# A change to a kernel

A Trainium2 kernel in raw Bass. Each change is traced through the code before it is run; then its result is given, and at the end why.

## The inputs

From the reference program:

~~~python
D_MODEL = 1024
BATCH = 1
SEQ = 256
DEPTH = 4
N_MIXERS = 3
HEAD_DIM = 64
RMS_EPS = 1e-6
NSA_HEADS = 16
NSA_GROUPS = 4
NSA_REP = NSA_HEADS // NSA_GROUPS
NSA_KV = NSA_GROUPS * HEAD_DIM
CMP_BLOCK = 32
CMP_STRIDE = 16
CMP_HIDDEN = 256
SLC_BLOCK = 64
SLC_TOPK = 16
WINDOW = 512
WIN_QBLOCK = 128
NSA_Q_CHUNK = 64
NSA_IN = NSA_HEADS * HEAD_DIM + 6 * NSA_KV + 3 * NSA_HEADS
NSA_SPLITS = [NSA_HEADS * HEAD_DIM + i * NSA_KV for i in range(7)]
MOBA_HEADS = 16
MOBA_BLOCK = 256
MOBA_TOPK = 3
MOBA_Q_CHUNK = 32
CONV_WIDTH = 3
D_FF = -(-8 * D_MODEL // (3 * 256)) * 256
DEPTH_2 = 2
GRID_W = 64
CTX_LEN = 256
Q_BLOCK = 128
ROPE_THETA = 10000.0
LN_EPS = 1e-5
D_FF_2 = 4 * D_MODEL
MLA_HEADS = 8
MLA_Q_RANK = 512
MLA_KV_RANK = 256
MLA_NOPE = 128
MLA_ROPE = 64
MLA_V = 128
NA_HEADS = 16
NA_HEAD_DIM = D_MODEL // NA_HEADS
NA_WIN_ROWS = 8
NA_WIN_COLS = 16
GQA_HEAD_DIM = 128
GQA_Q_HEADS = D_MODEL // GQA_HEAD_DIM
GQA_KV_HEADS = GQA_Q_HEADS // 4
def setup_inputs(seed=0):
    out = dict(first_inputs(seed))
    for name, value in second_inputs(seed + 1).items():
        if name != "x":
            out[name + "_2"] = value
    return out
def setup_inputs(seed=0):
    import zlib
    import numpy as np
    out = dict(_drawn_inputs(seed))
    spreads = {}
    factors = {'norm_final': 3.011,
     'nsa_cmp_pos_k': 6.396,
     'mla_q_norm_2': 8.0,
     'mla_kv_norm_2': 8.0,
     'na_b_qkv_2': 8.0,
     'na_rpb_2': 8.0}
    for name, (base, spread) in spreads.items():
        noise = np.random.default_rng([zlib.crc32(name.encode()), seed]).standard_normal(out[name].shape)
        drawn = base * np.exp(spread * noise) if base else spread * noise
        out[name] = __import__('jax').numpy.asarray(drawn.astype(out[name].dtype))
    for name, factor in factors.items():
        out[name] = (out[name] * factor).astype(out[name].dtype)
    return out
~~~

## The kernel

This version passes the check below. Parts that the changes do not touch are left out, as marked.

~~~python
from contextlib import ExitStack
import concourse.bass as bass
from concourse import mybir
from concourse.alu_op_type import AluOpType as ALU
import numpy as np
ACT = mybir.ActivationFunctionType
F32 = mybir.dt.float32
F32R = mybir.dt.float32r
AX_X = mybir.AxisListType.X
P = 128
D = 1024
S = 256
KD = D // P
HD = 64
GROUPS, REP, HEADS = 4, 4, 16
# ... lines 16 to 32 left out
LAT = slice(S, 2 * S)
HALF_TURN = [i ^ 16 for i in range(32)]
CTX = slice(0, S)
ALL = slice(0, 2 * S)
# ... lines 37 to 40 left out
PROGRAM = [("nsa", 0), ("ffn", 0), ("moba", 0), ("ffn", 1), ("conv", 0), ("ffn", 2), ("nsa", 1), ("ffn", 3),
           ("enter", 0), ("mla", 0), ("mlp", 0), ("na", 0), ("mlp", 1)]
WIDTHS = {
    "nsa": [UC] * 13 + [SMALL_UNIT] + [UC] * 5,
# ... lines 45 to 68 left out
            stage, arg, j = units[u + 1]
            many = int(j in ADA_AT.get(stage, ()))
            if stage == "mlp":
                many = ADA_MLP[arg][j]
            for _ in range(many):
                stream.append(("ada", ada))
                ada += 1
    return stream, ada
STREAM, ADA_UNITS = _stream()
NSA_FREED = range(2, 11)
GATE_UNITS = [n for n, (stage, j) in enumerate((stage, j) for stage, _ in PROGRAM for j in range(len(WIDTHS[stage])))
              if stage == "nsa" and j == 13]
HALF_FREED = [n for n, (stage, j) in enumerate((stage, j) for stage, _ in PROGRAM for j in range(len(WIDTHS[stage])))
              if stage == "nsa" and j in NSA_FREED]
STREAM_WIDTHS = [UNIT_WIDTHS[n] if kind == "weights" else D for kind, n in STREAM]
assert ADA_UNITS == MOD_TILES
SMALL = {}
_at = 0
for _name, _width in [
    ("norm_mix", 4 * KD), ("rms_eps", 1), ("ident", P), ("ones", P), ("norm_ffn", 4 * KD), ("norm_final", KD), ("ada_b", MOD_TILES),
    ("ln1_g", 2 * KD), ("ln1_b", 2 * KD), ("ln2_g", 2 * KD), ("ln2_b", 2 * KD), ("q_norm", QR), ("kv_norm", KR),
    ("na_bq", KD), ("na_bk", KD), ("conv_w", 3 * KD), ("pos", 2 * 2 * CMP_BLOCK // 2), ("ln_eps", 1),
    ("zero", 1), ("valid", 2), ("cmp_mask", 2 * CS), ("causal", 2 * P),
    ("cos", S), ("sin", S),
]:
    SMALL[_name] = slice(_at, _at + _width)
# ... lines 95 to 100 stand in the diff
    return "AD"[j % 2] if quarter < 3 else None
FIRST_SMALL = slice(0, SMALL["ones"].stop)
REST_SMALL = slice(SMALL["ones"].stop, N_SMALL)
class Counts:
    def __init__(self):
        self.n = {"unit": 0, "ada": 0, "A": 0, "D": 0, "E": 0, "mid": 0, "hid": 0, "relu": 0, "res": 0}
    def next(self, name):
        self.n[name] += 1
        return self.n[name] - 1
def halves(width):
    cut = -(-width // (2 * P)) * P
    return slice(0, cut), slice(cut, width)
def quarters(u):
    c = halves(UNIT_WIDTHS[u])[0]
    return slice(0, c.stop // 2), slice(c.stop // 2, c.stop)
def program(nc, weights, small, x_t, c_rows, ctx_t, na_bias, na_bv, out_t):
    with ExitStack() as ctx:
        def sem(name):
            return ctx.enter_context(nc.semaphore(name))
        def sb(name, shape, dt=F32):
            return ctx.enter_context(nc.sbuf_tensor(name, shape, dt))
        w_hi = sb("w_hi", [P, SLOTS, UC], F32R)
        w_lo_at = nc.sbuf_base
        w_lo = sb("w_lo", [P, SLOTS, UC], F32R)
        w_raw = nc.alloc_sbuf_tensor_at("w_raw", [P, SLOTS, UC], F32, offset=w_lo_at)
        X = sb("X", [P, KD, 2 * S])
# ... lines 127 to 163 left out
        q_sb, k_sb = qk[:, 0:KD], qk[:, KD:2 * KD]
        sq_sum = p_ring[:, 0, 0:S]
        ln_sum, ln_sq = p_ring[:, 2, :], p_ring[:, 1, :]
        y_acc = q_sb
        k_hi, k_lo = qk_r[:, 0:KD], qk_r[:, KD:2 * KD]
        na_q_hi, na_q_lo = qk_r[:, 0:KD, CTX], qk_r[:, 0:KD, LAT]
        na_k_hi = [h[:, c:c + 2 * S] for h in (hid_hi, hid_lo) for c in (6 * 2 * S, 7 * 2 * S, 10 * 2 * S)]
        na_k_hi += [t_ring_r[:, j, :] for j in range(2)]
        ps = ctx.enter_context(nc.psum_tensor("ps", [P, 8, 512], F32))
        BANK = {"A": 0, "D": 2, "E": 4}
        products = ps[:, 5:7, :].rearrange("p a (b n) -> p (a b) n", n=S)
        STAT = 7
        MLA_S, MLA_T, MLA_O = (0, 1, 3, 7), (4, 5), (2, 6)
        PAIR_S, PAIR_T, PAIR_O = ((0, 1), (6, 7)), (4, 5), (2, 3)
        MOBA_S, MOBA_T, MOBA_O = (6, 7), (4, 5), (2, 3)
        CMP_BANK = 7
        WARM_BANK = 6
        still = pe_sb[:, 4, :]
        CMP_SUM = (5, 6)
        MEAN, TOK, SPREAD = 4, 5, 6
        STREAM_BANKS = [(4, 5, 5), (7, 6, 6)]
        def col(name, i=0, n=1):
            return sm[:, SMALL[name].start + i:SMALL[name].start + i + n]
        ident, ones = col("ident", 0, P), col("ones", 0, P)
        warm = sem("warm")
        small_loaded, rest_loaded, x_loaded = sem("small_loaded"), sem("rest_loaded"), [sem(f"x_loaded{i}") for i in range(3)]
# ... lines 190 to 196 stand in the diff
        ada_sum, c_late_ready = sem("ada_sum"), sem("c_late_ready")
        res_sq, res_acc, sum_done = sem("res_sq"), sem("res_acc"), sem("sum_done")
        std_ready = sem("std_ready")
        ln = {e: sem(f"ln_{e}") for e in ("pair", "shift", "squared", "added", "summed", "mean", "totals", "var", "std",
                                          "recip", "spread")}
        recip_ready, spread_done = sem("recip_ready"), sem("spread_done")
        centered, x_norm = sem("centered"), sem("x_norm")
        normed, norm_hi, operand = sem("normed"), sem("norm_hi"), sem("operand")
        hid_f, hid_h, hid_ready = sem("hid_f"), sem("hid_h"), sem("hid_ready")
        low_copied, gate_scaled, silu_done = sem("low_copied"), sem("gate_scaled"), sem("silu_done")
        dve_step, act_step = sem("dve_step"), sem("act_step")
        att = {n: {e: sem(f"{n}_{e}") for e in ("s_ready", "s_taken", "exp_done", "p_ready", "t_ready",
# ... lines 209 to 216 stand in the diff
        low = {e: sem(f"low_{e}") for e in ("squared", "totals", "std", "recip", "spread")}
        low_high = {e: sem(f"low_high_{e}") for e in ("q", "k", "pe")}
        low_split = {e: sem(f"low_split_{e}") for e in ("q", "k", "pe")}
        na_high = {e: sem(f"na_high_{e}") for e in "qk"}
        na_split = {e: sem(f"na_split_{e}") for e in "qk"}
        bias_loaded = [sem(f"bias_loaded{i}") for i in range(4)]
        plain_high, plain_ready, rows_ready = sem("plain_high"), sem("plain_ready"), sem("rows_ready")
        plain_scaled, plain_relu = sem("plain_scaled"), sem("plain_relu")
        bv_loaded, stored, x_final, x_shared = sem("bv_loaded"), sem("stored"), sem("x_final"), sem("x_shared")
        def wait(eng, s, n):
            if n > 0:
                eng.wait_ge(s, n)
        def raw(u, c):
            return w_raw[:, u % SLOTS, c]
        gate_at = 2 * GROUPS * CS * 2 + 2 * 2 * GROUPS * P
        gate_both = hid_lo[:, gate_at:gate_at + KD * 6 * HEADS].rearrange("p (k x c) -> p k x c", x=2, c=3 * HEADS)
        def split_parts(u, j):
            c = halves(UNIT_WIDTHS[u])[j]
            if u in GATE_UNITS and j == 1:
                return gate_both[:, :, 0, :], gate_both[:, :, 1, :], raw(u, c).rearrange("p (k c) -> p k c", c=3 * HEADS)
            return w_hi[:, u % SLOTS, c], w_lo[:, u % SLOTS, c], raw(u, c)
        def unit(cnt, rings, banks=None):
            u, made = cnt.next("unit"), []
            for j, ring in enumerate(rings):
                p = cnt.next(ring)
                last = j == len(rings) - 1
# ... lines 243 to 373 left out
        c_act = [X[:, KD // 2 * j:KD // 2 * (j + 1), CTX] for j in range(2)]
# ... lines 375 to 382 left out
        LOW_RANK = (QR, KR)
# ... lines 384 to 387 left out
        mean_row = p_ring[:, 2, LAT]
# ... lines 389 to 401 left out
        block = ctx.enter_context(nc.Block())
        @block.sync
        def _(sp):
            def load(at):
                kind, n = STREAM[at]
                width = STREAM_WIDTHS[at]
                src = weights[:, at * UC:at * UC + width]
                if kind == "ada":
                    wait(sp, ada_sum, 4 + 2 * (n - 1))
                    if n == ADA_EARLY:
                        sp.wait_ge(att["mla0"]["o_ready"], MLA_H)
                    if n == MOD_LAST:
                        sp.wait_ge(att["na0"]["s_taken"], len(ITEMS["na0"]))
                    sp.dma_start(ada_w[:, n % 2, 0:width], src).then_inc(ada_landed[n % 2], 16)
                else:
                    for h, c in enumerate(halves(width)):
                        if h == 0 and n - SLOTS in HALF_FREED:
                            sp.wait_ge(half_free, HALF_FREED.index(n - SLOTS) + 1)
                        else:
                            wait(sp, unit_done, n - SLOTS + 1)
                        sp.dma_start(raw(n, c), src[:, c]).then_inc(landed[n % SLOTS][h], 16)
            load(0)
            x_rows = x_t.rearrange("(k p) t -> p k t", p=P)
            for h, tiles in enumerate((slice(0, 2), slice(2, 4), slice(4, KD))):
                sp.dma_start(X[:, tiles, LAT], x_rows[:, tiles]).then_inc(x_loaded[h], 16)
            for at in range(1, len(STREAM)):
                load(at)
            out = out_t.rearrange("(k p) t -> p k t", p=P)
            for h in range(4):
                tiles = slice(2 * h, 2 * h + 2)
                sp.wait_ge(x_final, min(tiles.stop, END_SHARED))
                wait(sp, x_shared, tiles.stop - END_SHARED)
                sp.dma_start(out[:, tiles, :], X[:, tiles, LAT]).then_inc(stored, 16)
            sp.wait_ge(stored, 64)
        @block.tensor
        def _(pe):
            cnt = Counts()
            n = dict(tile=0, hid=0, ln=0, chain=0, squares=0, res=0, recip=0, unit=None, fresh=None)
# ... lines 440 to 494 left out
            def fm_unit(rings, xs, tile_at=None, each=False, between=None):
                u, made = start_unit(rings)
                T = xs[0][0].shape[-1]
# ... lines 498 to 510 left out
                for j, (bank, p, (ready, _)) in enumerate(made):
# ... lines 512 to 514 left out
                    if j and u in HALF_FREED:
                        first = fm_tile(ps[:, bank, 0:T], u % SLOTS, len(xs), xs[0], True, False)
                        first.then_inc(half_free, 1)
# ... lines 518 to 568 left out
            def out_units(src, tile_ready, between=None, begun=0, many=4, first="D"):
                for i in range(begun, many):
                    fm_unit(2 * ("D" if i else first), src, None if i else lambda k: pe.wait_ge(tile_ready, k + 1), i == 0,
                            between if i == 1 else None)
# ... lines 573 to 575 left out
            def layer_mean(c, bank):
                pe.wait_ge(ln["summed"], n["chain"])
                mm(ps[:, bank, 0:c.stop - c.start], ones, ln_sum[:, c], True, True).then_inc(ln["mean"], 1)
            def layer_totals(c, tok_bank, many):
                pe.wait_ge(ln["summed"], n["chain"])
# ... lines 581 to 590 left out
            def layer_spread(first, many, bank, at):
                pe.wait_ge(ln["recip"], n["chain"])
# ... lines 593 to 596 left out
            def last_sums(T):
                n["ln"] += 1
                n["chain"] += 1
                tokens, last_x, last_sq = range(T // P), X[:, KD - 1, LAT], t_ring[:, (KD - 1) % 2, 0:T]
# ... lines 601 to 603 left out
                pe.wait_ge(ln["summed"], n["chain"])
                for j in tokens:
                    total(j, ln_sum[:, j * P:(j + 1) * P], False)
                mm(ps[:, MEAN, 0:T], ones, ln_sum[:, 0:T], True, False)
# ... lines 608 to 618 left out
                mm(ps[:, MEAN, 0:T], ones, last_x, False, True).then_inc(ln["mean"], 1)
                layer_spread(0, T // P, SPREAD, 0)
            def stream_mean(s_):
                n["chain"] += 1
# ... lines 623 to 638 left out
                        last = fm_tile(ps[:, q["bank"], 0:S], q["u"] % SLOTS, q["m"] * KD + k, xs[k], k == 0, k == KD - 1)
# ... lines 640 to 786 left out
            def run_nsa(j):
# ... lines 788 to 806 left out
                def folded():
                    pe.wait_ge(nsa[j]["gelu_raw"], 2 * j + 2)
# ... lines 809 to 812 left out
                    last.then_inc(nsa[j]["gelu_t"], 1)
                def compress(kv, h):
                    u, _ = unit(cnt, "")
                    begin(u)
                    pe.wait_ge(nsa[j]["blocks_ready"], 2 * j + kv + 1)
                    for l in range(8):
# ... lines 819 to 823 left out
                        if not ends:
                            sums = mm(both, blk[:, at:at + 2 * N], w_hi[:, u % SLOTS, c], h == 0 and l == 0, False)
                            if l == 4 and u in HALF_FREED:
                                sums.then_inc(half_free, 1)
# ... lines 828 to 865 left out
                pe.wait_ge(nsa[j]["gelu_ready"], 2 * j + 1)
# ... lines 867 to 870 left out
                pe.wait_ge(nsa[j]["gelu_ready"], 2 * j + 2)
# ... lines 872 to 876 left out
                pair_scores(f"nsa{j}", 0, PAIR_S[0])
# ... lines 878 to 880 left out
                last.then_inc(nsa[j]["gates_t"], 1)
# ... lines 882 to 900 left out
                def compressed_between(x):
                    for y in range(x + x // 3, x + x // 3 + 1 + (x % 3 == 2)):
                        score = compressed_score(y)
                    if y == 4 * REP - 1:
                        score.then_inc(nsa[j]["cmp_scores"], 1)
                value_piece(0, 0, compressed_between)
                def beside(i):
                    if i == 0:
                        value_piece(0, 1)
                        pe.wait_ge(nsa[j]["cmp_added"], 4 * (j + 1))
                        pair_scores(f"nsa{j}", 1, PAIR_S[1])
                        value_piece(1, 0)
                    if i == 2:
                        pe.wait_ge(nsa[j]["gates"], j + 1)
                    if i == 3:
                        pe.wait_ge(nsa[j]["cmp_t_taken"], 2 * j + 2)
                        drained()
                def behind(i):
                    if i == 2:
                        turned = att[f"nsa{j}"]["t_taken"]
                        value_piece(1, 1)
                        pe.wait_ge(nsa[j]["cmp_p"], j + 1)
# ... lines 923 to 928 left out
                        last.then_inc(nsa[j]["cmp_t"], 1)
                a = parts(a_hi, a_lo)
                pair_attention(f"nsa{j}", a, beside, 2, behind)
# ... lines 932 to 1149 left out
            def run_mlp(i):
# ... lines 1151 to 1156 left out
                def plain_up():
                    plain = [(plain_hi[:, k, :], plain_lo[:, k, :]) for k in range(KD)]
                    def arrives(k):
                        pe.wait_ge(plain_ready, k + 1)
                        if k == 5:
                            n["ln"] += 1
                            n["chain"] += 1
                            layer_totals(slice(0, S), TOK, KD)
                            layer_mean(slice(0, S), MEAN)
# ... lines 1166 to 1198 left out
                fm_unit("AA", parts(a_hi, a_lo, ALL))
                for _ in range(4):
                    fm_unit("AA", parts(a_hi, a_lo, LAT))
                def values_unit():
                    tm_unit(raw_tokens, [(tt, 0) for tt in range(4)], KV, KV)
                for _ in range(3):
                    values_unit()
                last_unit = {}
                def beside(i):
                    if i < 2:
                        value_part(last_unit, 4, (2 * i, 2 * i + 1))
                    if i == 3:
                        drained()
                a = parts(a_hi, a_lo, LAT)
                for e in "qk":
                    pe.wait_ge(na_split[e], KD)
                pair_attention("na0", a, beside)
                out_units(a, None, lambda: shift_mean(S), begun=1)
            pe.wait_ge(warm, 1)
            keep_warm(4)
            pe.wait_ge(small_loaded, 16)
            keep_warm(2)
            pe.wait_ge(hi_split, 2)
            keep_warm(1)
            pe.wait_ge(lo_split, 1)
            keep_warm(1)
# ... lines 1225 to 1230 stand in the diff
            n = dict(std=0, sum=0, tile=0, normed=0, ln=0, chain=0, squares=0, norm=0, low=0, step=0)
            def step(ins):
                ins.then_inc(act_step, 1)
                n["step"] += 1
            def split(u):
                for h in range(2):
                    wait(act, landed[u % SLOTS][h], 16 * (u // SLOTS + 1))
                    high, _, whole = split_parts(u, h)
                    nc.scalar.copy(high, whole).then_inc(hi_split, 1)
            def landed_half(u, j):
                wait(act, landed[u % SLOTS][j], 16 * (u // SLOTS + 1))
            def split_half(u, j):
                wait(act, landed[u % SLOTS][j], 16 * (u // SLOTS + 1))
                c = halves(UNIT_WIDTHS[u])[j]
                nc.scalar.copy(w_hi[:, u % SLOTS, c], raw(u, c)).then_inc(hi_split, 1)
            def ahead(u):
                if u + 2 < U:
                    split(u + 2)
            def next_unit(rings):
                return unit(cnt, rings)
            def drain(dst, made, rows=slice(0, P), func=None, ring="A", **kw):
                bank, p, (ready, count) = made
                wait(act, ready, count)
                src = ps[rows, bank, 0:dst.free_size()]
                if len(dst.shape) == 3:
                    src = src.rearrange("p (a b) -> p a b", a=dst.shape[1])
                nc.scalar.activation(dst, src, func or ACT.Copy, **kw).then_inc(taken[ring], 1)
# ... lines 1258 to 1262 left out
            def raw_tile(k, gain):
                r = cnt.next("res")
                if gain is not None:
                    n["tile"] += 1
                    nc.scalar.activation(a_hi[:, k, CTX], X[:, k, LAT], ACT.Copy, scale=gain[:, k:k + 1]).then_inc(norm_hi, 1)
                wait(act, res_acc, r - 1)
                nc.scalar.activation(t_ring[:, r % 2, 0:S], X[:, k, LAT], ACT.Square).then_inc(res_sq, 1)
            def residual_tile(made, k, gain, ring="D"):
# ... lines 1271 to 1275 left out
            def residual_deviation():
                n["sum"] += 1
                act.wait_ge(sum_done, n["sum"])
                nc.scalar.activation(stat[:, 0:S // P], ps[:, STAT, 0:S // P], ACT.Sqrt, bias=col("rms_eps"), scale=1.0 / D
# ... lines 1280 to 1287 left out
                        residual_tile(made[m], 2 * i + m, gain, ring)
                    ahead(u)
                residual_deviation()
            def layer_units(cols, T, layer, then=None, first="D"):
                n["ln"] += 1
                n["chain"] += 1
                r0 = n["squares"]
                n["squares"] += KD
                c0 = 4 * (n["ln"] - 1)
                for i in range(4):
                    u, made = next_unit(2 * (first if i == 0 else "D"))
                    if i < 3:
                        ahead(u)
                    else:
                        ready_sqrt()
                    for k in [[], [0, 1, 2, 3], [4, 5], [6, 7]][i]:
                        if k < 4:
                            act.wait_ge(centered, c0 + k + 1)
                        else:
                            act.wait_ge(taken["D"], made[k % 2][1] + 1)
                        wait(act, ln["added"], r0 + k - 1)
                        nc.scalar.activation(t_ring[:, k % 2, 0:T], X[:, k, cols], ACT.Square).then_inc(ln["squared"], 1)
                        if then:
                            if k == 0:
                                nc.scalar.copy(plain_hi[:, :, S:S + 1], mod_g[:, :, 0:1])
                                nc.scalar.copy(plain_hi[:, :, S + 1:PLAIN], mod_b[:, :, 0:1])
                            nc.scalar.activation(plain_hi[:, k, 0:S], X[:, k, cols], ACT.Copy, scale=mod_g[:, k, 0:1]
# ... lines 1315 to 1320 stand in the diff
                if then:
                    act.wait_ge(ln["mean"], n["chain"])
                    nc.scalar.activation(mean_row, ps[:, MEAN, 0:T], ACT.Copy, scale=-1.0 / D).then_inc(rows_ready, 1)
                    act.wait_ge(ln["spread"], n["chain"])
                    nc.scalar.copy(r_row[:, :], ps[:, SPREAD, 0:T]).then_inc(rows_ready, 1)
                else:
                    ahead(u)
                    x0 = n["norm"]
                    n["norm"] += KD
                    for k in range(END_SHARED):
                        act.wait_ge(x_norm, x0 + k + 1)
                        nc.scalar.activation(X[:, k, cols], X[:, k, cols], ACT.Identity, bias=col("ln2_b", layer * KD + k),
                                             scale=col("ln2_g", layer * KD + k)).then_inc(x_final, 1)
            def stream_layer(ring="D"):
                n["ln"] += 1
                r0 = n["squares"]
                n["squares"] += KD + 4
                c0 = 4 * (n["ln"] - 1)
                def square(i, k, c):
                    wait(act, ln["added"], r0 + i - 1)
                    nc.scalar.activation(t_ring[:, i % 2, c], X[:, k, c], ACT.Square).then_inc(ln["squared"], 1)
                def part_square(i, q):
                    act.wait_ge(taken[q["ring"]], q["p"] + 1)
                    square(i, q["k"], q["c"])
                def deviation(s_):
                    n["chain"] += 1
                    act.wait_ge(ln["var"], n["chain"])
                    nc.scalar.activation(ln_stat[:, 1, 2 * s_:2 * s_ + 2], ln_stat[:, 0, 2 * s_:2 * s_ + 2], ACT.Sqrt, bias=col("ln_eps")
                                         ).then_inc(ln["std"], 1)
                def modulated(k, c, side):
# ... lines 1351 to 1354 left out
                    nc.scalar.activation(t, X[:, k, c], ACT.Identity, bias=mod_b[:, k, side:side + 1], scale=mod_g[:, k, side:side + 1]
# ... lines 1356 to 1385 left out
            def attention(name, last_value):
                a, items = att[name], ITEMS[name]
                N = len(items) // 2
                for i in range(N + 2):
                    for x in range(2 * i, 2 * i + 2):
                        if i < N:
                            act.wait_ge(a["s_taken"], x + 1)
                            for r, (c, _) in enumerate(items[x]["rows"]):
                                last = nc.scalar.activation(p_slot[x % 4][:, c], p_slot[x % 4][:, c], ACT.Exp,
                                                            bias=negmax[:, x % 4, r:r + 1], scale=-1.0,
# ... lines 1396 to 1410 left out
            def pair_exps(name, i):
                act.wait_ge(att[name]["s_taken"], i + 1)
                rows, W = ITEMS[name][i]["rows"], WIDTH[name]
                for e in range(2):
                    for r, (c, _) in enumerate(rows):
                        at = p_pair(name, i)[:, e * W + c.start:e * W + c.stop]
                        x = len(rows) * e + r
                        last = nc.scalar.activation(at, at, ACT.Exp, bias=negmax[:, i % 4, x:x + 1], scale=-1.0,
# ... lines 1419 to 1452 left out
            def run_nsa(j):
                s = nsa[j]
# ... lines 1455 to 1473 left out
                for e in range(2):
                    act.dma_start(q_spare[half(1 - e), :, e, :],
                                  k_sb[half(e), 4:6, :].rearrange("p a (b t) -> p (a b) t", b=2)).then_inc(s["shifted"], 16)
                skip("AA", 2)
                def blocks_high(kv):
                    act.wait_ge(s["blocks"], kv + 3)
                    nc.scalar.copy(blk_hi[:, 16 * kv:16 * kv + 16, :], blk_n[:, 16 * kv:16 * kv + 16, :]).then_inc(s["blocks_hi"], 1)
                def sums_out(kv, u):
                    act.wait_ge(unit_done, u + 1)
                    nc.scalar.copy(gel_raw[:, kv * CMP_HIDDEN:(kv + 1) * CMP_HIDDEN], ps[:, CMP_SUM[kv], 0:CMP_HIDDEN]
                                   ).then_inc(s["gelu_raw"], 1)
# ... lines 1485 to 1499 left out
                nc.scalar.activation(gel, ps[:, GEL_BANK, 0:4 * GROUPS * CS], ACT.Gelu_apprx_tanh).then_inc(s["gelu"], 1)
# ... lines 1501 to 1514 left out
                for tt in range(2):
                    ins = nc.scalar.activation(gate[:, tt, :], ps[:, GATE_BANK, tt * 3 * HEADS:(tt + 1) * 3 * HEADS], ACT.Sigmoid,
                                               scale=stat[:, tt:tt + 1])
# ... lines 1518 to 1524 left out
                def window_values(tt):
                    bank, p, (ready, count) = made[tt]
                    wait(act, ready, count)
                    nc.scalar.activation(v_sb[:, tt, KV:2 * KV], ps[:, bank, 0:KV], ACT.Copy, scale=stat[:, tt:tt + 1]
                                         ).then_inc(taken["D"], 1)
                def beside(i):
                    if i == 0:
                        act.wait_ge(s["cmp_shifted"], j + 1)
                        nc.scalar.activation(cmp_s, cmp_s, ACT.Exp, scale=HD ** -0.5).then_inc(s["cmp_exp"], 1)
                    if i == 1:
                        window_values(0)
                def behind(i):
                    if i == 1:
                        window_values(1)
                        act.wait_ge(s["cmp_t"], j + 1)
                        for b in range(2):
                            nc.scalar.copy(v_sb[:, 2, b * 512:(b + 1) * 512], ps[:, PAIR_T[b], :]).then_inc(s["cmp_t_taken"], 1)
                    if len(ITEMS[f"nsa{j}"]) <= i < len(ITEMS[f"nsa{j}"]) + 2:
                        split_half(late_unit + 2, i - len(ITEMS[f"nsa{j}"]))
                pair_attention(f"nsa{j}", beside, behind)
                mixer_ends(col("norm_ffn", 3 * j * KD, KD), "A")
            def run_moba(_):
# ... lines 1547 to 1552 left out
                def evict(made, tt, unit_col):
                    bank, p, (ready, count) = made[tt]
                    wait(act, ready, count)
                    nc.scalar.activation(v_sb[:, tt, unit_col:unit_col + 2 * KV], ps[:, bank, :], ACT.Copy, scale=stat[:, tt:tt + 1]
# ... lines 1557 to 1599 left out
            def run_ffn(i):
# ... lines 1601 to 1644 left out
                def context_tile(k):
# ... lines 1646 to 1649 left out
                    nc.scalar.activation(norm_slot[k % 2], ctx_raw[:, k, :], ACT.Identity, bias=mods(0, 0, k, 1), scale=mods(0, 1, k, 1)
# ... lines 1651 to 1658 left out
            def run_enter(_):
                split(cnt.n["unit"] + 2)
                for k in range(KD):
# ... lines 1662 to 1664 left out
                    nc.scalar.activation(norm_slot[k % 2], X[:, k, LAT], ACT.Identity, bias=mods(0, 0, k, 0), scale=mods(0, 1, k, 0)
                                         ).then_inc(normed, 1)
                    high_tile(a_hi[:, k, LAT], norm_slot[k % 2])
            def run_mla(_):
# ... lines 1669 to 1671 left out
                def low_tiles(made, ring, dst, gain):
                    for m in range(2):
# ... lines 1674 to 1676 left out
                        nc.scalar.activation(dst[:, m, :], ps[:, bank, :], ACT.Copy, scale=gain[:, m:m + 1]).then_inc(norm_hi, 1)
# ... lines 1678 to 1683 left out
                def low_deviation(i):
                    act.wait_ge(low["totals"], i + 1)
                    nc.scalar.activation(low_stat[:, i, :], ps[:, LOW_TOK, 4 * i:4 * i + 4], ACT.Sqrt, bias=col("rms_eps"),
                                         scale=1.0 / (P * LOW_RANK[i])).then_inc(low["std"], 1)
# ... lines 1688 to 1691 left out
                low_tiles(made, "D", cq_hi[:, 2:4, :], col("q_norm", 2, 2))
# ... lines 1693 to 1714 left out
                def value(i):
# ... lines 1716 to 1718 left out
                    nc.scalar.activation(v_sb[:, tt, 512 * c:512 * c + 512], ps[:, bank, :], ACT.Copy, scale=low_stat[:, 1, tt:tt + 1]
# ... lines 1720 to 1731 left out
            def run_mlp(i):
# ... lines 1733 to 1760 left out
                def modulated(k):
# ... lines 1762 to 1765 left out
                    nc.scalar.activation(t, X[:, k, LAT], ACT.Identity, bias=mod_b[:, k, 0:1], scale=mod_g[:, k, 0:1]).then_inc(normed, 1)
# ... lines 1767 to 1788 left out
            def run_na(_):
# ... lines 1790 to 1805 left out
                for i in range(4):
                    u, made = next_unit("AA")
                    for m in range(2):
# ... lines 1809 to 1811 left out
                        scaled_q = dict(scale=HD ** -0.5, bias=col("na_bq", k))
# ... lines 1813 to 1830 left out
            run = dict(nsa=run_nsa, ffn=run_ffn, moba=run_moba, conv=run_conv, enter=run_enter, mla=run_mla, mlp=run_mlp, na=run_na)
            for stage_name, arg in PROGRAM:
                run[stage_name](arg)
        @block.vector
        def _(dve):
            cnt = Counts()
            n = dict(std=0, spread=0, tile=0, ln=0, ln_stream=0, chain=0, squares=0, step=0, norm=0, low=0, low_part=0)
            v = nc.vector
            def step(ins):
                ins.then_inc(dve_step, 1)
                n["step"] += 1
            def sync():
                dve.wait_ge(dve_step, n["step"])
# ... lines 1844 to 1886 left out
            def raw_low(k, gain):
# ... lines 1888 to 1891 left out
                v.scalar_tensor_tensor(a_lo[:, k, CTX], X[:, k, LAT], gain[:, k:k + 1], a_hi[:, k, CTX].bitcast(F32),
# ... lines 1893 to 1911 left out
            def layer_scales(gname, bname, layer, next_layer, chunk):
                g, b = col(gname, layer * KD, KD), col(bname, layer * KD, KD)
                j = (next_layer * ADA_CHUNKS + chunk) * KD
                shift, scale = mod[:, j:j + KD, :], mod[:, j + KD:j + 2 * KD, :]
                step(v.tensor_tensor(mod_g[:, :, :], scale, g.unsqueeze(2).to_broadcast([P, KD, 2]), ALU.mult))
                step(v.tensor_tensor(mod_b[:, :, :], scale, b.unsqueeze(2).to_broadcast([P, KD, 2]), ALU.mult))
# ... lines 1918 to 1921 left out
            def scale_residual(k, cols):
                step(v.tensor_scalar(X[:, k, cols], X[:, k, cols], alpha_g[:, k:k + 1], alpha_b[:, k:k + 1], ALU.mult, ALU.add))
# ... lines 1924 to 1933 left out
            def layer_begins(res, cols, T, r0, first="D", split_ahead=True):
                total = ln_sum[:, 0:T]
                def residual(k, m, ring="D"):
                    bank = ready(m)
                    for c, s_ in HALVES if cols == ALL else [(LAT, 0)]:
                        src = ps[:, bank, c] if cols == ALL else ps[:, bank, 0:S]
                        last = v.scalar_tensor_tensor(X[:, k, c], src, mods(*res, k, s_), X[:, k, c], ALU.mult, ALU.add)
                    last.then_inc(taken[ring], 1)
                def shifted(k):
                    return v.scalar_tensor_tensor(X[:, k, cols], ps[:, STAT, 0:T], -1.0 / (2 * P), X[:, k, cols], ALU.mult, ALU.add)
# ... lines 1944 to 1947 left out
                v.tensor_tensor(total, X[:, 0, cols], X[:, 1, cols], ALU.add).then_inc(ln["pair"], 1)
# ... lines 1949 to 1952 left out
                for q in range(2):
                    shifted(q).then_inc(centered, 1)
                dve.wait_ge(taken["D"], made[0][1] + 1)
                shifted(2).then_inc(centered, 1)
                residual(3, made[1])
                dve.wait_ge(taken["D"], made[1][1] + 1)
                shifted(3).then_inc(centered, 1)
                layer_squares(1, r0, slice(0, T))
                dve.wait_ge(centered, 4 * n["ln"])
                step(v.tensor_tensor(total, X[:, 2, cols], X[:, 3, cols], ALU.add))
# ... lines 1963 to 1966 left out
                return residual, shifted
            def layer_variance(tokens, bank):
                n["chain"] += 1
                many = tokens.stop - tokens.start
                mean, second = ln_stat[:, 1, tokens], ln_stat[:, 0, tokens]
                dve.wait_ge(ln["totals"], n["chain"])
                step(v.tensor_scalar(mean, ps[:, bank, 0:many], 1.0 / D, None, ALU.mult))
                sync()
                step(v.tensor_tensor(mean, mean, mean, ALU.mult))
                sync()
                v.scalar_tensor_tensor(second, ps[:, bank, 4:4 + many], 1.0 / D, mean, ALU.mult, ALU.subtract).then_inc(ln["var"], 1)
                dve.wait_ge(ln["mean"], n["chain"])
            def layer_recip(tokens):
                dve.wait_ge(ln["std"], n["chain"])
                v.reciprocal(ln_stat[:, 2, tokens], ln_stat[:, 1, tokens]).then_inc(ln["recip"], 1)
            def layer_units(res, cols, T, then=None, first="D"):
# ... lines 1983 to 1986 left out
                residual, shifted = layer_begins(res, cols, T, r0, first, False)
                total = ln_sum[:, 0:T]
                def plain_low(k):
# ... lines 1990 to 1993 left out
                    v.scalar_tensor_tensor(plain_lo[:, k, 0:S], X[:, k, cols], mod_g[:, k, 0:1], plain_hi[:, k, 0:S].bitcast(F32),
                                           ALU.mult, ALU.subtract).then_inc(plain_ready, 1)
                for i in range(2, 4):
                    u, made = next_unit("DD")
                    k = 2 * i
                    step(shifted(k))
# ... lines 2000 to 2003 left out
                    step(shifted(k + 1))
                    sync()
                    if i == 2:
                        residual(k + 1, made[1])
                    for m in range(2):
                        if i == 3:
                            residual(k + m, made[m])
                        dve.wait_ge(taken["D"], made[m][1] + 1)
                        sync()
                        if k + m == KD - 1 and not then:
                            continue
                        ins = v.tensor_tensor(total, total, X[:, k + m, cols], ALU.add)
                        if k + m == KD - 1 or k + m == KD - 2 and not then:
                            ins.then_inc(ln["summed"], 1)
                        else:
                            step(ins)
                        layer_squares(k + m, r0, slice(0, T))
                        if then and m == 0:
                            for q in (0, 1) if i == 2 else (4, 5):
                                plain_low(q)
                    if i < 3:
                        ahead(u)
                    if then:
                        for q in (2, 3) if i == 2 else (6, 7):
                            plain_low(q)
                tokens = slice(0, T // P)
                if then:
                    ahead(u)
                    layer_variance(tokens, TOK)
                    layer_recip(tokens)
                    return
                def center(k):
                    return v.scalar_tensor_tensor(X[:, k, cols], ps[:, MEAN, 0:T], -1.0 / D, X[:, k, cols], ALU.mult, ALU.add)
                layer_variance(tokens, TOK)
# ... lines 2038 to 2053 stand in the diff
                    v.tensor_scalar(X[:, k, cols], X[:, k, cols], col("ln2_g", KD + k), col("ln2_b", KD + k), ALU.mult, ALU.add
                                    ).then_inc(x_shared, 1)
            def split_half(u, j):
                wait(dve, hi_split, 2 * u + j + 1)
                c = halves(UNIT_WIDTHS[u])[j]
                minus(w_lo[:, u % SLOTS, c], raw(u, c), w_hi[:, u % SLOTS, c]).then_inc(lo_split, 1)
            def stream_layer(res, ring="D"):
                sync()
                n["ln"] += 1
                r0 = n["squares"]
                n["squares"] += KD + 4
                _, shifted = layer_begins(res, ALL, 2 * S, r0, ring)
                for k in range(4, KD):
                    step(shifted(k))
                sync()
                units, made = tail(cnt)
                after = units[1] + 1
                def arrives(q):
                    wait(dve, *q["ready"])
                    x = X[:, q["k"], q["c"]]
                    v.scalar_tensor_tensor(x, ps[:, q["bank"], 0:S], mods(*res, q["k"], int(q["c"] == CTX)), x, ALU.mult, ALU.add
                                           ).then_inc(taken[q["ring"]], 1)
                def counted(i, q):
                    dve.wait_ge(taken[q["ring"]], q["p"] + 1)
                    sync()
                    total = ln_sum[:, q["c"]]
                    ins = v.tensor_tensor(total, total, X[:, q["k"], q["c"]], ALU.add)
# ... lines 2081 to 2085 left out
                def center(k, s_):
                    x = X[:, k, (CTX, LAT)[s_]]
                    step(v.scalar_tensor_tensor(x, ps[:, STREAM_BANKS[s_][0], 0:S], -1.0 / D, x, ALU.mult, ALU.add))
                def normalized(k, s_):
                    x = X[:, k, (CTX, LAT)[s_]]
# ... lines 2091 to 2097 left out
                def stream(s_, beside):
                    tokens = slice(2 * s_, 2 * s_ + 2)
                    dve.wait_ge(ln["mean"], n["chain"] + 1)
                    center(0, s_)
                    center(1, s_)
                    layer_variance(tokens, STREAM_BANKS[s_][1])
                    center(2, s_)
                    center(3, s_)
                    layer_recip(tokens)
                    beside(-1)
                    for k in range(4, KD):
                        center(k, s_)
                    dve.wait_ge(ln["spread"], n["chain"])
# ... lines 2111 to 2149 left out
            def mixer_ends(gain, first="D"):
                step(v.memset(sq_sum, 0.0))
                sync()
                for i in range(4):
                    ring = first if i == 0 else "D"
                    u, made = next_unit(2 * ring)
                    for m in range(2):
                        bank = ready(made[m])
                        k = 2 * i + m
                        v.tensor_tensor(X[:, k, LAT], ps[:, bank, 0:S], X[:, k, LAT], ALU.add).then_inc(taken[ring], 1)
# ... lines 2160 to 2259 left out
            def run_nsa(j):
                s = nsa[j]
# ... lines 2262 to 2277 left out
                blocks = blk_f.rearrange("p (kv l g c) -> p kv l g c", kv=2, l=16, g=GROUPS)
                step(v.memset(blk_f.rearrange("p (n c) -> p n c", c=CS)[:, :, N_CMP:CS], 0.0))
                def add_positions(kv, shifted, pars=(0, 1)):
                    for par in pars:
                        pos = sm[half(par), SMALL["pos"].start + (j * 2 + kv) * 16:SMALL["pos"].start + (j * 2 + kv) * 16 + 16]
                        for pair in range(2):
                            e = 1 - par if shifted else par
                            g = 2 * pair + e
                            if shifted:
                                src = q_sb[half(par), kv * GROUPS + g, S:2 * S]
                            else:
                                src = k_sb[half(par), 4 + kv, pair * S:(pair + 1) * S]
                            src = src.rearrange("p (c o) -> p c o", o=CMP_STRIDE)
                            for late in range(2):
                                at = src[:, late:late + N_CMP, par:CMP_STRIDE:2].rearrange("p c l -> p l c")
                                ps_ = pos[:, late * 8:late * 8 + 8].unsqueeze(2).to_broadcast([HD, 8, N_CMP])
                                ins = v.tensor_tensor(blocks[half(par), kv, late * 8:late * 8 + 8, g, 0:N_CMP], at, ps_, ALU.add)
                    if pars[-1] == 1:
                        ins.then_inc(s["blocks"], 1)
                def keys(br):
                    return scaled_unit(lambda pair: k_sb[:, 2 * br + pair, 0:S])
                def blocks_low(kv):
                    c = slice(16 * kv, 16 * kv + 16)
                    dve.wait_ge(s["blocks_hi"], 2 * j + kv + 1)
                    minus(blk_lo[:, c, :], blk_n[:, c, :], blk_hi[:, c, :]).then_inc(s["blocks_ready"], 1)
                def compressed(kv):
                    return lambda pair: k_sb[:, 4 + kv, pair * S:(pair + 1) * S]
                def unit_around(dst, between, ring="A"):
                    u, made = next_unit(2 * ring)
                    scaled(made[0], dst(0), ring)
                    between(u)
                    scaled(made[1], dst(1), ring)
                    ahead(u)
                def first_positions(kv):
# ... lines 2312 to 2318 stand in the diff
                before = cnt.n["A"], cnt.n["D"]
                ahead(scaled_unit(compressed(0)))
                sync()
                unit_around(compressed(1), lambda u: first_positions(0), "D")
                unit_around(queries(0), lambda u: first_positions(1))
                unit_around(queries(1), lambda u: moved_positions(0))
                blocks_low(0)
                u, made = next_unit("AA")
                scaled(made[0], queries(2)(0))
                add_positions(1, True, (0,))
                split_half(u + 2, 0)
                add_positions(1, True, (1,))
                scaled(made[1], queries(2)(1))
                split_half(u + 2, 1)
                skip("")
                ahead(scaled_unit(queries(3)))
                step(v.memset(vg_hi.bitcast(F32), 0.0))
                blocks_low(1)
                skip("")
                ahead(keys(0))
                step(v.memset(vg_lo.bitcast(F32), 0.0))
                skip("")
                ahead(keys(1))
                step(v.memset(p_cmp, 0.0))
                skip("")
                dve.wait_ge(s["blocks_ready"], 2 * j + 2)
                step(v.memset(v_sb[:, 3, :], 0.0))
# ... lines 2346 to 2351 left out
                dve.wait_ge(s["gelu"], j + 1)
# ... lines 2353 to 2355 left out
                minus(kg_lo, k_gel, kg_hi).then_inc(s["gelu_ready"], 1)
# ... lines 2357 to 2363 left out
                ins.then_inc(s["gelu_ready"], 1)
# ... lines 2365 to 2372 left out
                pair_reduce(f"nsa{j}", 0, PAIR_S[0])
# ... lines 2374 to 2404 left out
                pair_attention(f"nsa{j}", u + 2, beside, begun=1)
# ... lines 2406 to 2473 left out
                    v.tensor_tensor(conv_z[:, k, :], ps[:, bank, 0:S], c, ALU.mult).then_inc(taken["D"], 1)
# ... lines 2475 to 2497 left out
                        v.tensor_tensor(y, ps[:, bank, 0:S], y, ALU.mult).then_inc(taken["D"], 1)
# ... lines 2499 to 2504 left out
            def run_ffn(i):
# ... lines 2506 to 2526 left out
                    v.tensor_tensor(y, both[:, 0], both[:, 1], ALU.mult).then_inc(taken["D"], 1)
# ... lines 2528 to 2539 left out
                def down(k):
# ... lines 2541 to 2547 left out
                    x, total = X[:, k, LAT], down_slot[k % 2]
# ... lines 2549 to 2553 left out
                    v.tensor_tensor(x, x, total, ALU.add).then_inc(taken["D"], 1)
# ... lines 2555 to 2573 left out
            def run_enter(_):
                norm_row()
                split(cnt.n["unit"] + 2)
                for k in range(KD + 1):
                    if k < KD:
                        v.scalar_tensor_tensor(X[:, k, LAT], X[:, k, LAT], col("norm_final", k), r_row[:, :], ALU.mult, ALU.mult
# ... lines 2580 to 2590 left out
                for k in range(KD):
                    step(v.tensor_scalar(X[:, k, LAT], X[:, k, LAT], ALPHA, None, ALU.mult))
                    step(v.tensor_scalar(X[:, k, CTX], ctx_raw[:, k, :], ALPHA, None, ALU.mult))
# ... lines 2594 to 2622 left out
                low_tiles(0, made, "D", cq_hi[:, 2:4, :], cq_lo[:, 2:4, :], col("q_norm", 2, 2))
# ... lines 2624 to 2696 left out
            def run_mlp(i):
# ... lines 2698 to 2724 left out
                def plain_up(j):
                    u, made = next_unit(PLAIN_RINGS[j])
                    if j == 0:
                        dve.wait_ge(rows_ready, 2)
# ... lines 2729 to 2731 left out
                    for m in range(2):
# ... lines 2733 to 2737 left out
                        v.scalar_tensor_tensor(z, mean_row, plain_gb[:, m, 0:1], ps[:, bank, 0:S], ALU.mult, ALU.add
# ... lines 2739 to 2745 left out
                def normalize(k):
                    step(v.tensor_tensor(X[:, k, LAT], X[:, k, LAT], mean_row, ALU.add))
                    sync()
                    n["norm"] += 1
                    v.tensor_tensor(X[:, k, LAT], X[:, k, LAT], r_row[:, :], ALU.mult).then_inc(x_norm, 1)
# ... lines 2751 to 2798 left out
                for q in range(4):
                    up(q)
                    for k in (2 * q, 2 * q + 1):
                        for c, s_ in HALVES if i == 0 else [(LAT, 0)]:
                            y = y_acc[:, k, c] if i == 0 else y_acc[:, k, 0:S]
                            step(v.scalar_tensor_tensor(X[:, k, c], y, mods(i, 5, k, s_), X[:, k, c], ALU.mult, ALU.add))
# ... lines 2805 to 2853 left out
            run = dict(nsa=run_nsa, ffn=run_ffn, moba=run_moba, conv=run_conv, enter=run_enter, mla=run_mla, mlp=run_mlp, na=run_na)
# ... lines 2855 to 2863 left out
def _units(i):
# ... lines 2865 to 2867 left out
    for stage_name, j in PROGRAM:
        if stage_name == "nsa":
# ... lines 2870 to 2984 left out
    for at, (kind, _) in enumerate(STREAM):
# ... lines 2986 to 3003 left out
~~~

## The check

Each version is built for the chip and then run in the instruction-level simulator with its race detector on. The run must end, and the outputs must be finite and agree with the reference within bounds. A version can fail by a data race, a semaphore race, a deadlock, NaN or inf, wrong values, a read of memory that it has not written, or a refusal by the build. The simulator fills memory that was never written with NaN and refuses most reads of bytes that still belong to an earlier tile.

## Change 1, to the kernel above

~~~diff
--- before.py
+++ after.py
@@ -95,6 +95,7 @@
     _at += _width
 N_SMALL = _at
 END_SHARED = 6
+POOL_CENTERS = 5
 PLAIN = S + 2
 PLAIN_RINGS = ["AA", "DD", "AA", "DD"]
 def last_ring(quarter, j):
@@ -190,7 +191,7 @@
         landed = [[sem(f"landed{i}_{h}") for h in range(2)] for i in range(SLOTS)]
         hi_split, lo_split = sem("hi_split"), sem("lo_split")
         unit_done, quarter_high = sem("unit_done"), sem("quarter_high")
-        half_free = sem("half_free")
+        half_free, pool_centered = sem("half_free"), sem("pool_centered")
         mid_ready = sem("mid_ready")
         taken = {r: sem(f"taken_{r}") for r in "ADE"}
         c_loaded, c_late_loaded, ada_landed = sem("c_loaded"), sem("c_late_loaded"), [sem("ada_landed0"), sem("ada_landed1")]
@@ -209,8 +210,8 @@
                                                 "t_taken", "pv_done", "o_hi", "o_ready")}
                for n in ("nsa0", "nsa1", "moba0", "mla0", "na0")}
         nsa_once = {e: sem(e) for e in ("gelu_t", "gates_t", "gates", "cmp_scores", "cmp_added", "cmp_shifted", "cmp_exp", "cmp_p", "cmp_t",
-                                     "cmp_t_taken", "blocks_hi", "blocks_ready", "gelu_raw", "gelu", "gelu_ready")}
-        nsa = [{e: sem(f"{e}{j}") for e in ("shifted", "blocks")} | nsa_once
+                                     "shifted", "cmp_t_taken", "blocks_hi", "blocks_ready", "gelu_raw", "gelu", "gelu_ready")}
+        nsa = [{e: sem(f"{e}{j}") for e in ("blocks",)} | nsa_once
                for j in range(2)]
         conv_hi, conv_ready = sem("conv_hi"), sem("conv_ready")
         ctx_loaded, rope_ready, mods_ready = sem("ctx_loaded"), sem("rope_ready"), sem("mods_ready")
@@ -1225,6 +1226,11 @@
             run = dict(nsa=run_nsa, ffn=run_ffn, moba=run_moba, conv=run_conv, enter=run_enter, mla=run_mla, mlp=run_mlp, na=run_na)
             for stage_name, arg in PROGRAM:
                 run[stage_name](arg)
+        @block.gpsimd
+        def _(pool):
+            pool.wait_ge(rows_ready, 3)
+            for k in range(POOL_CENTERS, KD):
+                nc.gpsimd.tensor_tensor(X[:, k, LAT], X[:, k, LAT], mean_row, ALU.add).then_inc(pool_centered, 1)
         @block.scalar
         def _(act):
             cnt = Counts()
@@ -1315,6 +1321,9 @@
                                                  ).then_inc(plain_high, 1)
                 if then:
                     ahead(u)
+                if not then:
+                    act.wait_ge(ln["mean"], n["chain"])
+                    nc.scalar.activation(mean_row, ps[:, MEAN, 0:T], ACT.Copy, scale=-1.0 / D).then_inc(rows_ready, 1)
                 act.wait_ge(ln["var"], n["chain"])
                 nc.scalar.activation(ln_stat[:, 1, 0:T // P], ln_stat[:, 0, 0:T // P], ACT.Sqrt, bias=col("ln_eps")
                                      ).then_inc(ln["std"], 1)
@@ -2038,16 +2047,14 @@
                 step(center(0))
                 step(center(1))
                 layer_recip(tokens)
-                for k in range(2, 6):
+                for k in range(2, POOL_CENTERS):
                     step(center(k))
                 dve.wait_ge(ln["spread"], n["chain"])
                 sync()
                 n["norm"] += KD
                 for k in range(KD):
-                    if k + 6 < KD:
-                        step(center(k + 6))
-                    if k == 6:
-                        sync()
+                    if k >= POOL_CENTERS:
+                        dve.wait_ge(pool_centered, k - POOL_CENTERS + 1)
                     v.tensor_tensor(X[:, k, cols], X[:, k, cols], ps[:, SPREAD, 0:T], ALU.mult).then_inc(x_norm, 1)
                 dve.wait_ge(x_norm, n["norm"])
                 for k in range(END_SHARED, KD):
@@ -2312,7 +2319,7 @@
                     dve.wait_ge(taken["AD"[kv]], before[kv] + 2)
                     add_positions(kv, False)
                 def moved_positions(kv):
-                    dve.wait_ge(s["shifted"], 32)
+                    dve.wait_ge(s["shifted"], 32 * j + 32)
                     add_positions(kv, True)
                 def queries(i):
                     return lambda m: q_sb[:, 2 * i + m, 0:S]
~~~

### Trace

**Step 1. The hunks, in order.**
1. `POOL_CENTERS = 5`, a constant.
2. `pool_centered`, a new semaphore.
3. `shifted` moves from one semaphore per `j` to one shared by both `nsa` stages.
4. A new `@block.gpsimd` waits `rows_ready` at 3, then adds `mean_row` into `X[:, k, LAT]` for k = 5, 6, 7.
5. The scalar `layer_units`, when `then` is unset, waits `ln["mean"]`, copies bank 4 into `mean_row` and raises `rows_ready`.
6. The vector `layer_units` centres k = 0 to 4 only. It waits `pool_centered` for k = 5 to 7, and the centring of 6 and 7 with its `sync()` is gone.
7. The wait in `moved_positions` becomes `32 * j + 32`.

**Step 2. Semaphore budget and names.** `shifted0` and `shifted1` become one `shifted`, and `pool_centered` is added. No printed name collides with `shifted`; the layer dictionary uses the prefix `ln_`.

**Step 3. Can the shared `shifted` be met too early?** For j = 0 the `for e in range(2)` loop on the scalar queue issues two DMAs of 16 each, so the count goes to 32 and the vector engine waits 32. For j = 1 it goes from 32 to 64 and the wait is 64. The Trainium skill's DMA page warns that two DMAs in flight on one semaphore make intermediate values meaningless; both waits ask for the full sum of everything issued so far. Could the j = 1 DMAs help meet the first wait? Between them lie moba, conv and three ffn stages. The scalar stream of `nsa` 0 also waits `act.wait_ge(s["blocks"], kv + 3)`, whose last increments come from `add_positions(kv, True)` after that first wait. The j = 1 DMAs therefore come after it. Other users of `shifted` would have to stand in lines left out; none is printed.

**Step 4. Does `rows_ready` at 3 name the right event?** The `then` path raises it twice, for `mean_row` and `r_row`, and the vector `plain_up` waits 2. In `PROGRAM` the `then` path serves the stage before `("mlp", 1)`, since `plain_up` with its layer chain lies in `run_mlp`. The call without `then` writes `x_final`, so it is the final norm. The count is 1, 2, then 3, all from one in-order scalar queue, so 3 can only be the new copy. The calls themselves are left out, but `x_final` and the store loop at the end of the sync stream fit this reading.

**Step 5. Is `mean_row` free, and does it hit `ln_sum`?** `mean_row = p_ring[:, 2, LAT]` is columns 256 to 511. `ln_sum = p_ring[:, 2, :]` is used here as `ln_sum[:, 0:T]` with T = 256, columns 0 to 255. They are disjoint. Earlier readers of `mean_row` are the vector `plain_up` and `normalize`, at the start of mlp 1. The new write follows `ln["mean"]`, whose matmul follows `ln["summed"]`, raised much later on the vector queue. The old value is dead by then.

**Step 6. Pool against earlier accesses of X tiles 5 to 7.**
- The vector engine's last sum is k = 6: `k + m == KD - 2 and not then` raises `summed`. Tile 7 takes `continue`, and tile 5's addition precedes in the chain.
- `residual(7)` writes X tile 7 after `summed`. The scalar square of tile 7 waits `taken["D"]` at `made[k % 2][1] + 1`, so the scalar engine has that write before its copy.
- The squares read tiles 5 to 7 earlier on the strict FIFO scalar queue than the copy that raises `rows_ready`.
- The tensor engine reads tile 7 as `last_x` in the very matmul that raises `ln["mean"]`.

All of these precede the pool write.

**Step 7. The pool operation.** Output and both inputs are [128, 256] fp32 in SBUF, so the rule against PSUM on that engine is kept. Each core works on its own partitions, and the three instructions touch different tiles. The cross-core staleness that the Trainium skill warns of for consecutive pool instructions does not arise.

**Step 8. The vector loop by hand.** Centres 0 and 1, `layer_recip`, then 2, 3, 4, all counted by `step`; `sync()` after the `spread` wait covers them. For k = 0 to 4 it multiplies at once. k = 5 waits `pool_centered` 1, k = 6 waits 2, k = 7 waits 3, and the pool raises exactly 3. The removed `sync()` served centres 6 and 7, which no longer run there. The later `dve.wait_ge(x_norm, n["norm"])` still covers the affine of tiles 6 and 7, and the scalar affine of tile 5 waits its own `x_norm`. Values agree: `-1/D * mean + X` is now formed in two fp32 operations.

**Step 9. Is there a cycle?** The scalar engine now waits `ln["mean"]` before `ln["var"]`. In `last_sums` the mean matmul is issued before `layer_spread`, which alone waits `recip`. The mean depends on sums and squares already issued, not on `std`. The pool waits on the scalar copy, and the vector engine on the pool; nothing returns to the copy. The loop does not exist.

**Step 10. Bank 4 has two readers.** The scalar copy reads `ps[:, MEAN, 0:T]` after `ln["mean"]`. The vector `center(0)` reads the same bank after `dve.wait_ge(ln["mean"], n["chain"])`. No wait orders these two reads; the first order between the engines afterwards is `ln["std"]`, which comes after `center(1)`. The Trainium skill says that two engines on one bank and quadrant collide on the chip, reads included. The bytes are not written by either, so no ordering of the two changes a value in a memory model. Whether the simulator's detector reports a pair of reads is not printed. This stays open as the main risk, and would be a data race if met.

**Step 11. Forecast.** Semaphore counts, tile ownership and the wait chain close. The riskiest new access in data terms is the pool's in-place write of X tile 7, closed by the square's wait on `taken["D"]` together with `pool.wait_ge(rows_ready, 3)`. The unordered pair of bank 4 reads is the one fault that could be reported. Since no write takes part in it, a pass is forecast by a narrow margin, with a bank conflict next.

Verdict before the run: it passes the check (chance of passing: 57 in 100).

### Result

The version failed with a data race.

~~~text
PsumBankConflict: PSUM bank conflict (core 0): Activation READ(ps) and the earlier DVE READ(ps) both use PSUM bank 4, partitions 0-31, and nothing orders them: the earlier instruction is DVE instruction #3498 and engine Activation is only synchronized with DVE instructions through #3493.
Prior Instruction I-27744 : DVE TensorScalarPtr out=[dt.float32@X_set+768:[[4096, 128], [1, 256]]] in=[dt.float32@ps_set+2048:[[4096, 128], [1, 256]], -0.0009765625, dt.float32@X_set+768:[[4096, 128], [1, 256]]] op0=AluOpType.mult reverse0=False op1=AluOpType.add reverse1=False apply_transpose=False is_tensor_scalar_addr=False is_scalar_tensor_tensor=True is_tensor_tensor_scan=False negate_second_output=False  update:S[dve_step]++1
Current Instruction I-21576 : ACT Activation wait:S[ln_mean]>=6 out=[dt.float32@p_ring_set+1280:[[1536, 128], [1, 256]]] in=[dt.float32@ps_set+2048:[[4096, 128], [1, 256]], 0, -0.0009765625, 0] func=ActivationFunctionType.Copy  update:S[rows_ready]++1
~~~

## Trying a fix

Step 10 found this fault. The current `Activation` is the new `mean_row` copy at `ln_mean` 6; the prior instruction I-27744 is `center(1)`, since `X_set+768` is tile 1's `LAT`. Both read bank 4. The vector engine must wait for the copy's `rows_ready` before centring.

~~~diff
--- before.py
+++ after.py
@@ -2045,4 +2045,5 @@
                     return v.scalar_tensor_tensor(X[:, k, cols], ps[:, MEAN, 0:T], -1.0 / D, X[:, k, cols], ALU.mult, ALU.add)
                 layer_variance(tokens, TOK)
+                dve.wait_ge(rows_ready, 3)
                 step(center(0))
                 step(center(1))
~~~

Every vector read of `ps[:, MEAN, 0:T]` now follows the scalar copy's completion. The copy needs only `ln["mean"]`, and stands before the scalar wait on `ln["var"]`, which is raised before the new wait anyway, so no cycle forms. The count 3 is the one the pool uses: two from the `then` path, one here. No semaphore or space is added. A hidden race in the pool's tiles or a left-out use of `mean_row` remains the smaller risk. Chance of passing: 86 in 100.

The patched version passed the check.

The run confirms that `dve.wait_ge(rows_ready, 3)` removes the bank 4 conflict, and no hidden race in the pool's tiles appeared; the patched version was not run on a chip. The patch cures the fault and keeps the pool's share of the centring. It gives up any overlap of centres 0 and 1 with the scalar copy; centres 2 to 4 already followed the copy, through the wait of `layer_recip` on `ln["std"]`, which the scalar queue raises after it. For the same reason the copy, where it stands, cannot be made to wait for all five centres: centres 2 to 4 wait for `ln["std"]`, so that would be a deadlock. The calls of `layer_units` are left out, so the claim that this copy makes the third raise of `rows_ready` rests on the printed uses and the passing run.

## Why change 1 failed

The deciding rule is the message's own, and it counts a read against a read: two engines on one PSUM bank and the same partitions need an order. Before the change the scalar engine did not read bank 4 on this path. On the `then` path it did, but there the vector engine returned before `center`. Such a pair can also go wrong on a chip: the Trainium skill's PSUM page reports `PSUM_COLLISION` and wrong data when such reads overlap.

The trace in hindsight. Step 10 found the exact pair and the absence of an order, then left it open: "The bytes are not written by either, so no ordering of the two changes a value in a memory model." Step 11 built the pass on "no write takes part in it". That assumed a bank conflict needs a write, although step 10 had just said that the collision rule has "reads included". The check's fault list names a data race, and the result reports this `PsumBankConflict` as one.

The printed lines settled the conflict: the scalar lines added in the diff, the last line of `layer_variance`, and `center`. It should have been closed as the failure.

Of the deciding steps, 3, 4, 6 and 9 hold, on `shifted`, `rows_ready`, the tiles given to the pool and the absence of a cycle. The patched version keeps those parts and passes.

To carry over. When a change gives a second engine a read of a PSUM bank that another engine already reads in the same 32-partition quadrant, look for a wait that orders the two reads. Being released by the same semaphore gives no such order, and the absence of a write does not excuse the pair.
